# A change to a kernel

A Trainium2 kernel in Tile. Each change is traced through the code before it is run; then its result is given, and at the end why.

## The inputs

From the reference program:

~~~python
D_MODEL = 2048
BATCH = 1
SEQ = 256
DEPTH = 1
DEC_BATCH = 1
DEC_SEQ = 32
PAST_LEN = 512
CHUNK = 64
D_POOL = 1024
POOL_WINDOWS = (2, 4, 8, 16)
N_POOL_GROUPS = 4
POOL_GROUP = D_POOL // N_POOL_GROUPS
POOL_HIST = max(POOL_WINDOWS) - 1
D_SSD = 2048
SSD_HEAD_DIM = 64
SSD_HEADS = D_SSD // SSD_HEAD_DIM
SSD_GROUPS = 2
HEADS_PER_GROUP = SSD_HEADS // SSD_GROUPS
D_STATE = 128
SSD_CONV = 4
CONV_DIM = D_SSD + 2 * SSD_GROUPS * D_STATE
D_MIX = D_POOL + D_SSD
D_IN_PROJ = D_POOL + D_SSD + CONV_DIM + SSD_HEADS
D_FF = 5632
FFN_CONV = 3
EPS = 1e-6
kernel_name = "pool_ssd_hybrid_streaming_step"
_drawn_inputs = setup_inputs
def setup_inputs(seed: int = 0) -> dict:
    key = jax.random.key(seed)
    ks = jax.random.split(key, 32)
    f32 = jnp.float32
    nrm = lambda k, shape, sc: jax.random.normal(k, shape, f32) * sc
    gain = lambda k, shape: 1.0 + 0.1 * jax.random.normal(k, shape, f32)
    dt0 = jnp.exp(jax.random.uniform(ks[10], (DEPTH, SSD_HEADS), f32, np.log(1e-3), np.log(1e-1)))
    return {
        "x_prompt": nrm(ks[0], (BATCH, SEQ, D_MODEL), 1.0),
        "x_sample": nrm(ks[1], (DEC_BATCH, DEC_SEQ, D_MODEL), 1.0),
        "cache_pool": nrm(ks[2], (DEPTH, DEC_BATCH, POOL_HIST, D_POOL), 1.0),
        "state_ssd_conv": nrm(ks[3], (DEPTH, DEC_BATCH, SSD_CONV - 1, CONV_DIM), 1.0),
        "state_ssd": nrm(ks[4], (DEPTH, DEC_BATCH, SSD_HEADS, SSD_HEAD_DIM, D_STATE), 0.1),
        "state_ffn_conv": nrm(ks[5], (DEPTH, DEC_BATCH, FFN_CONV - 1, 2 * D_FF), 1.0),
        "norm_mix_pre": gain(ks[6], (DEPTH, D_MODEL)),
        "w_in": nrm(ks[7], (DEPTH, D_MODEL, D_IN_PROJ), D_MODEL ** -0.5),
        "w_pool": nrm(ks[8], (DEPTH, N_POOL_GROUPS, POOL_GROUP, POOL_GROUP), POOL_GROUP ** -0.5),
        "pool_scale": gain(ks[9], (DEPTH, D_POOL)),
        "ssd_conv_w": nrm(ks[11], (DEPTH, SSD_CONV, CONV_DIM), SSD_CONV ** -0.5),
        "ssd_conv_b": nrm(ks[12], (DEPTH, CONV_DIM), 0.02),
        "ssd_dt_bias": dt0 + jnp.log(-jnp.expm1(-dt0)),
        "ssd_a_log": jnp.log(jax.random.uniform(ks[13], (DEPTH, SSD_HEADS), f32, 1.0, 16.0)),
        "ssd_d": gain(ks[14], (DEPTH, SSD_HEADS)),
        "ssd_norm": gain(ks[15], (DEPTH, D_SSD)),
        "w_out": nrm(ks[16], (DEPTH, D_MIX, D_MODEL), D_MIX ** -0.5),
        "norm_mix_post": gain(ks[17], (DEPTH, D_MODEL)),
        "norm_ffn_pre": gain(ks[18], (DEPTH, D_MODEL)),
        "w_up": nrm(ks[19], (DEPTH, D_MODEL, 2 * D_FF), D_MODEL ** -0.5),
        "ffn_conv_w": nrm(ks[20], (DEPTH, FFN_CONV, 2 * D_FF), FFN_CONV ** -0.5),
        "ffn_conv_b": nrm(ks[21], (DEPTH, 2 * D_FF), 0.02),
        "w_down": nrm(ks[22], (DEPTH, D_FF, D_MODEL), D_FF ** -0.5),
        "norm_ffn_post": gain(ks[23], (DEPTH, D_MODEL)),
    }
def setup_inputs(seed=0):
    import zlib
    import numpy as np
    out = dict(_drawn_inputs(seed))
    spreads = {}
    factors = {'ffn_conv_b': 3.462}
    for name, (base, spread) in spreads.items():
        noise = np.random.default_rng([zlib.crc32(name.encode()), seed]).standard_normal(out[name].shape)
        drawn = base * np.exp(spread * noise) if base else spread * noise
        out[name] = __import__('jax').numpy.asarray(drawn.astype(out[name].dtype))
    for name, factor in factors.items():
        out[name] = (out[name] * factor).astype(out[name].dtype)
    return out
~~~

## The kernel

This version passes the check below. Parts that the changes do not touch are left out, as marked.

~~~python
from contextlib import ExitStack
import concourse.bass as bass
import concourse.tile as tile
from concourse import mybir
from concourse._compat import with_exitstack
from concourse.masks import make_identity
F32 = mybir.dt.float32
F32R = mybir.dt.float32r
AF = mybir.ActivationFunctionType
ALU = mybir.AluOpType
AX = mybir.AxisListType
PSUM = bass.MemoryType.PSUM
DRAM = bass.MemoryType.DRAM
P = 128
TC = {"schedule_with_timeline_sim": True}
D_MODEL = 2048
NP_ = 256
NS = 32
NT = NP_ + NS
D_POOL = 1024
D_SSD = 2048
CONV = 2560
HEADS = 32
D_FF = 5632
EPS = 1e-6
KD = D_MODEL // P
NX = D_SSD // P
NF = D_FF // P
NXC = CONV // P
NU = D_POOL // P
BLK = ((0, P), (P, P), (NP_, NS))
WINDOWS = (2, 4, 8, 16)
HALF = NF // 2
MW = 416
EVAC = 100
XS_RATE = (0, 0, 1, 0, 1, 0, 1, 0)
Z_RATE = (1, 0, 1, 1, 0, 1, 1, 0)
TAIL = NT - P
# ... lines 39 to 76 left out
):
    nc = tc.nc
    act, dve, pool, pe, sp = nc.scalar, nc.vector, nc.gpsimd, nc.tensor, nc.sync
    def rows(ap):
        return ap.rearrange("o (t p) -> (o t) p", p=P)
    def rows3(ap):
        return ap.rearrange("o r (t p) -> (o r t) p", p=P)
    def rows4(ap):
        return ap.rearrange("o b r (t p) -> (o b r t) p", p=P)
    const = ctx.enter_context(tc.tile_pool(name="const", bufs=1))
    wpool = ctx.enter_context(tc.tile_pool(name="wpool", bufs=4))
    apool = ctx.enter_context(tc.tile_pool(name="apool", bufs=16))
    bpool = ctx.enter_context(tc.tile_pool(name="bpool", bufs=20))
    acc_ps = ctx.enter_context(tc.tile_pool(name="acc_ps", bufs=5, space=PSUM))
    aux_ps = ctx.enter_context(tc.tile_pool(name="aux_ps", bufs=3, space=PSUM))
    dram = ctx.enter_context(tc.tile_pool(name="dram", bufs=1, space=DRAM))
    def aux(shape, name):
        return aux_ps.tile(shape, F32, tag="aux", name=name)
    def atile(name):
        return apool.tile([P, 2, NT], F32R, tag="a", name=name)
    def btile(name):
        return bpool.tile([P, NT], F32, tag="b", name=name)
    def split_from(a, src, scale=None):
        if scale is None:
            act.activation(a[:, 0, :], src, AF.Copy)
            dve.tensor_tensor(a[:, 1, :], src, a[:, 0, :].bitcast(F32), op=ALU.subtract)
        else:
            return (
                act.activation(a[:, 0, :], src, AF.Copy, scale=scale),
                dve.scalar_tensor_tensor(
                    a[:, 1, :], src, scale, a[:, 0, :].bitcast(F32), op0=ALU.mult, op1=ALU.subtract
                ),
            )
    ahead = [0]
    def fetch_w(view, kb, nk, c0, nc_):
        raw = wpool.tile([P, nk, nc_], F32, tag="raw", name="raw")
        with tc.high_priority(offset=ahead[0]):
            sp.dma_start(out=raw, in_=view[:, kb : kb + nk, c0 : c0 + nc_])
        return raw
    def split_w(raw, kb, nk, nc_, after=()):
        out = []
        step = min(nk, 1024 // nc_)
        for k in range(0, nk, step):
            n = min(step, nk - k)
            hi = wpool.tile([P, n, nc_], F32R, tag="hi", name="whi")
            lo = wpool.tile([P, n, nc_], F32R, tag="lo", name="wlo")
# ... lines 123 to 130 left out
    def split_narrow(raw, kb, nk, nc_, after):
        both = xin.tile([P, nk, 2, nc_], F32R, tag="both", bufs=2, name="both")
        with ExitStack() as order:
            order.enter_context(tc.high_priority(offset=ahead[0]))
            for ins in after:
                order.enter_context(tc.issue_after(ins.ins))
            act.activation(both[:, :, 0, :], raw, AF.Copy)
            dve.tensor_tensor(both[:, :, 1, :], raw, both[:, :, 0, :].bitcast(F32), op=ALU.subtract)
        return [(kb + k, both[:, k, :, :].rearrange("p r c -> p (r c)")) for k in range(nk)]
    def mm3(out, wh, wl, a, start, stop):
        pe.matmul(out, wh, a[:, 0, :], start=start, stop=False)
        pe.matmul(out, wh, a[:, 1, :], start=False, stop=False)
        pe.matmul(out, wl, a[:, 0, :], start=False, stop=stop)
    def project(view, groups, acts, ksplit, before=None, done=None, spare=(), hold=(), behind=None):
        n_all = sum(-(-w // P) for _, w in groups)
        accs = [acc_ps.tile([P, NT], F32, tag="acc", name="acc") for m in range(n_all - len(spare))]
        accs.extend(spare)
        k_first, k_last = ksplit[0][0], ksplit[-1][0] + ksplit[-1][1] - 1
        after = before(*ksplit[0]) if before else None
        for i, (kb, n) in enumerate(ksplit):
            raws = [fetch_w(view, kb, n, c0, w) for c0, w in groups]
            nxt = None
            if before and i + 1 < len(ksplit):
                nxt = before(*ksplit[i + 1])
            m0 = 0
            for raw, (c0, w) in zip(raws, groups):
                if w < P:
                    for k, both in split_narrow(raw, kb, n, w, after or ()):
                        o = accs[m0][: 2 * w, :]
                        pe.matmul(o, both, acts[k][:, 0, :], start=k == k_first, stop=False)
                        pe.matmul(o, both, acts[k][:, 1, :], start=False, stop=k == k_last)
                    continue
                parts = split_w(raw, kb, n, w, ((after or ()) if m0 else ()) + (hold if i else ()))
                for q, part in enumerate(parts):
                    for m in range(w // P):
                        c = slice(m * P, (m + 1) * P)
                        with ExitStack() as order:
                            if behind and part[-1][0] == k_last and m0 + m + 1 == n_all:
                                order.enter_context(tc.issue_after(behind[-1].ins))
                            for k, hi, lo in part:
                                mm3(accs[m0 + m], hi[:, c], lo[:, c], acts[k], k == k_first, k == k_last)
                        if done and i + 1 == len(ksplit) and q + 1 == len(parts):
                            done(m0 + m, accs[m0 + m])
                m0 += w // P
            after = nxt
        return accs
    def blocks_out(d, t, src, pool_):
        s = pool_.tile([P, NT], F32, tag="blocks", bufs=1, name="blocks")
        dve.transpose(s, src)
        dv = d[:, t * P : (t + 1) * P].rearrange("(j r) (i f) -> i r j f", r=32, f=32)
        for i in range(4):
            sp.dma_start(out=dv[i], in_=s[32 * i : 32 * (i + 1), :].rearrange("r (j f) -> r j f", f=32))
    K16 = [(0, 8), (8, 8)]
    ident = const.tile([P, P], F32, name="ident")
    make_identity(nc, ident)
    ones = const.tile([P, P], F32, name="ones")
    pool.memset(ones, 1.0)
    tri = const.tile([P, P], F32, name="tri")
# ... lines 189 to 191 left out
    eps_t = const.tile([P, 1], F32, name="eps_t")
    pool.memset(eps_t, EPS)
    warm = const.tile([P, 1], F32, name="warm")
    tc.keep_in_program_order(act.activation(warm, eps_t, AF.Copy))
    rec = const.tile([P, 16], F32, name="rec")
    for t in range(16):
        pool.memset(rec[:, t : t + 1], 1.0 / (t + 1))
    scan_one = const.tile([HEADS, NT], F32, name="scan_one")
# ... lines 200 to 202 left out
    sel = const.tile([HEADS, 2], F32, name="sel")
    pick = const.tile([HEADS, NX], F32, name="pick")
# ... lines 205 to 207 left out
    sel64 = const.tile([HEADS, 2, 64], F32, name="sel64")
    dve.tensor_copy(sel64, sel.unsqueeze(2).broadcast_to([HEADS, 2, 64]))
    NE = 4
    ebuf = []
    for i in range(NE):
        e = const.tile([P, 326], F32, name=f"ebuf{i}")
# ... lines 214 to 216 left out
    xin = start.enter_context(tc.tile_pool(name="xin", bufs=1))
    g0_in = xin.tile([KD, P], F32, name="g0_in")
    act.dma_start(out=g0_in, in_=rows(norm_mix_pre))
    pb_in = xin.tile([108, P], F32, name="pb_in")
# ... lines 221 to 224 left out
    xt = xin.tile([P, 2, D_MODEL], F32, name="xt")
    xs_ = xin.tile([NS, D_MODEL], F32, name="xs_")
    xpv = x_prompt.rearrange("o (b p) d -> p (o b) d", p=P)
    pa_in = xin.tile([124, P], F32, name="pa_in")
# ... lines 229 to 232 left out
    pc_in = xin.tile([120, P], F32, name="pc_in")
    pool.dma_start(out=pc_in, in_=rows4(cache_pool))
    hp = const.tile([HEADS, 3], F32, name="hp")
    for i, v in enumerate((ssd_dt_bias, ssd_a_log, ssd_d)):
        pool.dma_start(out=hp[:, i : i + 1], in_=v.rearrange("o h -> h o"))
    pf_in = xin.tile([NF * 2, 6, P], F32, name="pf_in")
# ... lines 239 to 243 left out
    def columns(src, n, name):
        o = const.tile([P, n], F32, name=name)
        p_ = aux([P, n], "pt")
        pe.transpose(p_, src, ident[:n, :n])
        dve.tensor_copy(o, p_)
        return o
    g_mix_pre = columns(g0_in, KD, "g0")
    xn = []
    xT = xin.tile([P, KD, NT], F32, name="xT")
    xT_d = dram.tile([P, KD, NT], F32, name="xT_d")
# ... lines 254 to 269 left out
    def parameters():
# ... lines 271 to 273 left out
        g_ffn_post = pb[:, 92:108]
        pa = columns(pa_in, 124, "pa")
        pah = const.tile([P, 100], F32, name="pah")
        act.activation(pah, pa[:, 0:100], AF.Copy, scale=0.5)
        p_scale = pa[:, 100:108]
        g_ssd = const.tile([P, NX], F32, name="g_ssd")
        act.activation(g_ssd, pa[:, 108:124], AF.Copy, scale=0.5)
        pc = columns(pc_in, 120, "pc")
        pf = const.tile([P, 6, NF * 2], F32, name="pf")
# ... lines 283 to 289 left out
    def first_in(kb, n):
        if kb == 12:
            prm.extend(parameters())
        return input_tiles(kb, n)
    win = w_in.rearrange("o (k p) c -> p (o k) c", p=P)
    O_Z, O_X = D_POOL, D_POOL + D_SSD
    O_B, O_C, O_DT = O_X + D_SSD, O_X + D_SSD + 256, O_X + CONV
# ... lines 297 to 300 left out
    ssum = xin.tile([P, 3], F32, name="ssum")
    pool.memset(ssum, 1.0)
    junk = xin.tile([P, D_MODEL], F32, name="junk")
# ... lines 304 to 306 left out
    rs = xin.tile([P, 3], F32, name="rs")
    act.activation(rs, ssum, AF.Sqrt, bias=eps_t, scale=1.0 / D_MODEL)
    dve.reciprocal(rs, rs)
    p_ = aux([P, NT], "prs")
# ... lines 311 to 314 left out
    rstd = const.tile([P, NT], F32, tag="spread", bufs=3, name="rstd")
    dve.tensor_copy(rstd, p_)
    pb, pah, g_mix_post, g_ffn_pre, g_ffn_post, pa, p_scale, g_ssd, pc, pf = prm
    start.close()
    mixer = ExitStack()
    mp = mixer.enter_context(tc.tile_pool(name="mixer", bufs=1))
    sc_stage = const.tile([P, 2, 3, NXC], F32, name="sc_stage")
    np_stage = const.tile([P, 2, 15, NU], F32, name="np_stage")
# ... lines 323 to 327 left out
    def conv_in(i, p_):
        e = ebuf[n_conv[0] % NE]
        n_conv[0] += 1
        with tc.high_priority(offset=EVAC):
            dve.tensor_tensor(e[:, 3:259], p_[:, :NP_], rstd[:, :NP_], op=ALU.mult)
            dve.tensor_tensor(e[:, 262:294], p_[:, NP_:], rstd[:, NP_:], op=ALU.mult)
        pool.tensor_copy(e[:, 259:262], hist_c[:, :, i])
        return e
    def conv_out(i, e, out):
# ... lines 337 to 339 left out
        c = mp.tile([P, 291], F32, tag="conv", bufs=2, name="conv")
# ... lines 341 to 345 left out
        th = mp.tile([P, 291], F32, tag="tanh", bufs=2, name="tanh")
# ... lines 347 to 349 left out
    v = mp.tile([HEADS, NT], F32, tag="z", bufs=4, name="v")
    dve.tensor_tensor(v, first[4][:HEADS, :], rstd[:HEADS, :], op=ALU.mult)
    v_lo = mp.tile([HEADS, NT], F32, tag="sq", bufs=2, name="v_lo")
# ... lines 353 to 357 left out
    def htile(name, n=NT, tag=None):
        return mp.tile([HEADS, n], F32, tag=tag or name, name=name, bufs={"z": 4}.get(tag, 2) if tag else 1)
# ... lines 360 to 362 left out
    act.activation(e_, e_, AF.Exp, scale=-1.0)
# ... lines 364 to 383 left out
    g = mp.tile([HEADS, 4, MW], F32, tag="m", bufs=2, name="g")[:, 0, :]
# ... lines 385 to 393 left out
    g_d = dram.tile([HEADS, MW], F32, name="g_d")
# ... lines 395 to 399 left out
    tok = mp.tile([P, 3, 2, HEADS], F32, name="tok")
    tokd = const.tile([P, 3, HEADS], F32, name="tokd")
    for b, (o, go) in enumerate(((0, 0), (P, 256), (TAIL, MW - P))):
        p_ = aux([P, 3, HEADS], "ptok")
# ... lines 404 to 413 left out
    p_ = aux([P, 2 * NX], "phv")
    pe.matmul(p_, sel64.rearrange("h r q -> h (r q)"), hv, start=True, stop=True)
    dcol = const.tile([P, 2 * NX], F32, name="dcol")
# ... lines 417 to 422 left out
    b_d = dram.tile([NT, 2 * P], F32, name="b_d")
    cbt = mp.tile([P, 2, MW], F32, name="cbt")
# ... lines 425 to 427 left out
        p_ = aux([P, MW], "pcb")
# ... lines 429 to 439 left out
    xs = []
    ready = []
    def ssd_first(q):
        gb = mp.tile([P, 4, MW], F32, tag="gb", bufs=2, name="gb")
        sp.dma_start(out=gb, in_=g_d[4 * q : 4 * q + 4, :].unsqueeze(0).broadcast_to([P, 4, MW]))
        h0 = mp.tile([P, 2 * P], F32, tag="h0", bufs=2, name="h0")
# ... lines 446 to 450 left out
        h0t = mp.tile([P, 2, P], F32, tag="h0t", bufs=2, name="h0t")
        dve.transpose(h0t.rearrange("p i c -> p (i c)"), h0)
        ce = mp.tile([P, 4, NS], F32, tag="ce", bufs=2, name="ce")
# ... lines 454 to 457 left out
    def ssd_quad(q):
# ... lines 459 to 462 left out
        xk = mp.tile([P, 3, 2 * P], F32, tag="xk", bufs=1, name="xk")
# ... lines 464 to 466 left out
        xw = mp.tile([P, 3, 2 * P], F32, tag="xw", bufs=2, name="xw")
# ... lines 468 to 471 left out
        m = mp.tile([P, 4, MW], F32, tag="m", bufs=2, name="m")
# ... lines 473 to 478 left out
        act.activation(m, m, AF.Exp, scale=-1.0)
# ... lines 480 to 501 left out
        for i in range(2):
            t = 2 * q + i
            dve.scalar_tensor_tensor(xs[t], xs[t], dcol[:, t : t + 1], ys[i], op0=ALU.mult, op1=ALU.add)
    def token_sums(p_, sq, first_, last_, pin=False):
        for b, o in enumerate((0, P, NT - P)):
            ins = pe.matmul(
                p_[:, b : b + 1], sq[:, o : o + P], ones[:, 0:1],
                start=first_ and b == 0, stop=last_ and b == 2, skip_group_check=True,
            )
            if pin:
                tc.keep_in_program_order(ins)
    def token_rstd(p_, scale, name):
        o = const.tile([P, 3], F32, tag="trs", bufs=2, name=name)
        act.activation(o, p_[:, 0:3], AF.Sqrt, bias=eps_t, scale=scale)
        dve.reciprocal(o, o)
        return o
    spread_last = []
    def spread(rs, name, pin=False, out=None):
        p_ = aux([P, NT], name) if out is None else out
        for b, (o, n) in enumerate(BLK):
            ins = pe.matmul(
                p_[:, o : o + n], rs[:, b : b + 1].broadcast_to([P, P]), ident[:, P - n :], start=True, stop=True
            )
            spread_last[:] = [ins]
            if pin:
                tc.keep_in_program_order(ins)
        return p_
    def rstd_all(sq, scale, name):
        p_ = aux([P, 4], "psum_t")
        token_sums(p_, sq, True, True)
        return spread(token_rstd(p_, scale, name), name)
    def copy_out(p_, pool_, name):
        o = pool_.tile([P, NT], F32, tag="spread", bufs=3, name=name)
        act.activation(o, p_, AF.Copy)
        return o
    def sq_add(accum, src, pool_, first_):
        if first_:
            act.activation(accum, src, AF.Square)
        else:
            q = pool_.tile([P, NT], F32, tag="sq", bufs=2, name="sq")
            act.activation(q, src, AF.Square)
            pool.tensor_tensor(accum, accum, q, op=ALU.add)
    gsum = [mp.tile([P, NT], F32, tag="gsum", bufs=2, name="gsum") for _ in range(2)]
    zs = {}
    def gate_in(t, p_):
        z = mp.tile([P, NT], F32, tag="z", bufs=4, name="z")
        with tc.high_priority(offset=EVAC):
            dve.tensor_tensor(z, p_, rstd, op=ALU.mult)
        zs[t] = z
    def gate_silu(t):
        th = mp.tile([P, NT], F32, tag="tanh", bufs=2, name="tanh_z")
        act.activation(th, zs[t], AF.Tanh, scale=0.5)
        dve.scalar_tensor_tensor(zs[t], th, 1.0, zs[t], op0=ALU.add, op1=ALU.mult)
    def gate_mul(t):
        dve.tensor_tensor(xs[t], xs[t], zs[t], op=ALU.mult)
        sq_add(gsum[t // 8], xs[t], mp, t % 8 == 0)
    def xs_evac(i, ps):
        for j in range(2):
            xs_in[2 * i + j] = conv_in(2 * i + j, ps[j])
    def xs_conv(i):
        for j in range(2):
            o = btile("xs")
            conv_out(2 * i + j, xs_in[2 * i + j], o)
            blocks_out(xs_d, 2 * i + j, o, mp)
            xs.append(o)
    xs_d = dram.tile([NT, D_SSD], F32, name="xs_d")
# ... lines 568 to 571 left out
    rg = []
    def run_quads(n):
        for _ in range(n):
            if quads and 2 * quads[0] + 1 < len(xs):
                done[0] = 2 * quads[0] + 1
                ssd_quad(quads.pop(0))
    def run_gates():
        while gates and gates[0] in zs and gates[0] <= done[0]:
            gate_mul(gates.pop(0))
# ... lines 581 to 585 left out
    for i in range(NX // 2):
# ... lines 587 to 595 left out
        if i == 4:
            assert gates[0] >= 8
            rg.append(copy_out(rstd_all(gsum[0], 0.25 / 1024, "rg0"), const, "rg0_"))
        if i > 4:
            for t in range(3 * i - 15, min(8, 3 * i - 12)):
                dve.tensor_tensor(xs[t], xs[t], rg[0], op=ALU.mult)
    run_quads(NX)
    run_gates()
    assert not gates and not quads
    def state_out(stage, n, outs, pool_):
        for s in range(2):
            p_ = aux([n, P], "pso")
            pe.transpose(p_, stage[:, s, :], ident)
            o = pool_.tile([P, P], F32, tag="so", bufs=2, name="so")
            act.activation(o[:n, :], p_, AF.Copy)
            sp.dma_start(out=outs[s], in_=o[:n, :])
    ups = [project(win, [(768, 256)], xn, K16)]
    rg.append(copy_out(rstd_all(gsum[1], 0.25 / 1024, "rg1"), const, "rg1_"))
    mixer.close()
    outp = ExitStack()
    op_ = outp.enter_context(tc.tile_pool(name="outp", bufs=1))
    ubuf = []
    for i in range(4):
        e = op_.tile([P, 350], F32, name=f"ubuf{i}")
# ... lines 620 to 625 left out
    def pool_in(i, p_):
        u = u_of[i] = ubuf[n_u[0] % 4]
        n_u[0] += 1
        with tc.high_priority(offset=EVAC):
            dve.tensor_tensor(u[:, 15:271], p_[:, :NP_], rstd[:, :NP_], op=ALU.mult)
            dve.tensor_tensor(u[:, 286:318], p_[:, NP_:], rstd[:, NP_:], op=ALU.mult)
        pool.tensor_copy(u[:, 271:286], hist_u[:, :, i])
    def pool_tile(i):
        u = u_of[i]
        w = WINDOWS[i // 2]
        pool.tensor_copy(
            np_stage[:, :, :, i], u[:, 256:350].rearrange("p (s c) -> p s c", c=47)[:, :, 0:15]
        )
        cur, k = u, 1
        while k < w:
            s = op_.tile([P, 318], F32, tag="win", bufs=3, name="win")
            dve.tensor_tensor(s[:, 2 * k - 1 :], cur[:, 2 * k - 1 : 318], cur[:, k - 1 : 318 - k], op=ALU.add)
            cur, k = s, 2 * k
        dve.scalar_tensor_tensor(
            cur[:, 15 : 14 + w], cur[:, 15 : 14 + w], float(w), rec[:, : w - 1], op0=ALU.mult, op1=ALU.mult
        )
        d = op_.tile([P, NT], F32, tag="dpool", bufs=2, name="dpool")
        dve.scalar_tensor_tensor(d[:, :NP_], cur[:, 15:271], 1.0 / w, u[:, 15:271], op0=ALU.mult, op1=ALU.subtract)
        dve.scalar_tensor_tensor(d[:, NP_:], cur[:, 286:318], 1.0 / w, u[:, 286:318], op0=ALU.mult, op1=ALU.subtract)
        a = op_.tile([P, 2, NT], F32R, tag="du", bufs=4, name="du")
        split_from(a, d)
        uin[i] = a
    wpv = w_pool.rearrange("o g (k p) c -> p (o g k) c", p=P)
    def pool_group(i):
        raw = fetch_w(wpv, 2 * i, 2, 0, 256)
        wq = split_w(raw, 0, 2, 256)[0]
        for j in range(2):
            o = acc_ps.tile([P, NT], F32, tag="acc", name="acc")
            c = slice(j * P, (j + 1) * P)
            for k, hi, lo in wq:
                mm3(o, hi[:, c], lo[:, c], uin[2 * i + k], k == 0, k == 1)
            a = op_.tile([P, 2, NT], F32R, name=f"mixp{2 * i + j}")
            split_from(a, o, p_scale[:, 2 * i + j : 2 * i + j + 1])
            mix[2 * i + j] = a
    for n, i in enumerate((3, 2, 1, 0)):
        ps = ups.pop() if n == 0 else project(win, [(256 * i, 256)], xn, K16)
        for j in range(2):
            pool_in(2 * i + j, ps[j])
        for t in range(8 + 2 * n, 10 + 2 * n):
            dve.tensor_tensor(xs[t], xs[t], rg[1], op=ALU.mult)
# ... lines 671 to 674 left out
    for t in range(NX):
        a = atile("mixs")
        split_from(a, xs[t], g_ssd[:, t : t + 1])
        mix[NU + t] = a
        if t == 3:
# ... lines 680 to 682 left out
    xT = op_.tile([P, KD, NT], F32, name="xT2")
    x1 = []
    msum = op_.tile([P, NT], F32, name="msum")
# ... lines 686 to 688 left out
    def mix_out(p_):
# ... lines 690 to 693 left out
        else:
            q = op_.tile([P, NT], F32, name=f"msq{m}")
            with tc.high_priority(offset=400):
                act.activation(q, p_, AF.Square)
            last_sq.append(q)
        if m == KD - 1:
            for i, q in enumerate(last_sq):
                token_sums(p_m, q, False, i == 1, pin=True)
        act.activation(o, p_, AF.Copy, scale=g_mix_post[:, m : m + 1])
        x1.append(o)
    btok = op_.tile([P, 2, 3, P], F32, name="btok")
    for gi in range(2):
# ... lines 706 to 709 left out
    def state_in(t, spare=False):
        if spare:
            xw, a = btile("xw_p"), btile("xw_s")
            xp, xq, h = xw[:, : 2 * P], a[:, :P], a[:, P : 2 * P]
        else:
            a = op_.tile([P, 2, NT], F32R, tag="du", bufs=4, name="xw")
            a = a.rearrange("p r c -> p (r c)").bitcast(F32)
            xp, xq, h = a[:, : 2 * P], a[:, 2 * P : 3 * P], a[:, 3 * P : 4 * P]
        c = slice(t * P, (t + 1) * P)
        w = tokd[:, :, 2 * t : 2 * t + 2]
        pool.dma_start(out=xp.rearrange("p (b c) -> p b c", b=2), in_=xs_d[:NP_, c].rearrange("(b p) c -> p b c", p=P))
        pool.dma_start(out=xq, in_=xs_d[TAIL:, c])
        pool.dma_start(out=h, in_=h0v[:, t, :])
        for x_, w_, n in ((xp, w[:, 0:2, :], 2), (xq, w[:, 2:3, :], 1)) if spare else ((a[:, : 3 * P], w, 3),):
            o = x_.rearrange("p (b r q) -> p b r q", b=n, r=2)
            dve.tensor_tensor(o, o, w_.unsqueeze(3).broadcast_to([P, n, 2, 64]), op=ALU.mult)
        dve.tensor_scalar(h, h, dcol[:, NX + t : NX + t + 1], None, op0=ALU.mult)
        return xp, xq, h
    def state_mm(t, xp, xq, h, pin=False):
        gi = t // 8
        st = acc_ps.tile([P, 2, P], F32, tag="acc", name="pst")
        for o, x_, b in ((0, xp[:, :P], 0), (0, xp[:, P:], 1), (1, xq, 2)):
            ins = pe.matmul(st[:, o, :], x_, btok[:, gi, b, :], start=b != 1, stop=b != 0)
            if pin:
                tc.keep_in_program_order(ins)
        ho = op_.tile([P, 318], F32, tag="win", bufs=3, name="ho")[:, : 2 * P].rearrange("p (r c) -> p r c", r=2)
        act.activation(ho, st, AF.Copy)
        pool.tensor_tensor(ho[:, 1, :], ho[:, 1, :], h, op=ALU.add)
        sp.dma_start(out=hpv[:, t, :], in_=ho[:, 0, :])
        sp.dma_start(out=hsv[:, t, :], in_=ho[:, 1, :])
    LATE = NX - 6
    late_in = []
    def mix_before(g):
        def hook(kb, n):
            if g == 0 and kb == 0:
                pool_group(0)
            if g == 7 and kb == 0:
                token_sums(p_m, msum, True, False)
        return hook
    for grp in ((0, 1), (2,), (3,), (4,), (5,), (6,), (7,)):
# ... lines 750 to 753 left out
        if grp[0] < 6:
            for t in range(LATE * (grp[0] - 2) // 4, LATE * (grp[0] - 1) // 4) if grp[0] else ():
                state_mm(t, *state_in(t))
        elif grp[0] == 6:
            late_in = [state_in(t, t >= LATE + 4) for t in range(LATE, NX)]
        if grp[0] == 0:
            sp.dma_start(out=xT, in_=xT_d)
            state_out(sc_stage.rearrange("p s r t -> p s (r t)"), 60, (rows4(new_sconv_p), rows4(new_sconv_s)), op_)
            state_out(np_stage.rearrange("p s r t -> p s (r t)"), 120, (rows4(new_pool_p), rows4(new_pool_s)), op_)
    rm_t = token_rstd(p_m, 1.0 / D_MODEL, "rm")
    for t in range(LATE, LATE + 2):
        state_mm(t, *late_in[t - LATE], pin=True)
    rm_p = spread(rm_t, "rm", pin=True)
    for t in range(LATE + 2, NX):
        state_mm(t, *late_in[t - LATE], pin=True)
    up_acc = [aux([P, NT], "acc_x") for _ in range(2)]
    hn = []
    late = []
    xsum = op_.tile([P, NT], F32, name="xsum")
    squares = {}
    for s in range(KD + 2):
# ... lines 775 to 779 left out
        if 0 <= s - 1 < KD:
# ... lines 781 to 790 left out
            q = xsum if t == 0 else op_.tile([P, NT], F32, tag="sq", bufs=2, name="sq")
            act.activation(q, x1[t], AF.Square)
            squares[t] = q
            hn.append(a)
        if 0 < s - 2:
            tc.keep_in_program_order(dve.tensor_tensor(xsum, xsum, squares.pop(s - 2), op=ALU.add))
    norm_2 = []
    def ffn_rstd():
        if not norm_2:
            p_r = aux([P, NT + 4], "psum_r")
            token_sums(p_r[:, NT:], xsum, True, True)
            with tc.high_priority(offset=800):
                rs = token_rstd(p_r[:, NT:], 1.0 / D_MODEL, "r2")
                norm_2.append(copy_out(spread(rs, "r2", out=p_r[:, :NT]), const, "r2_"))
        return norm_2[0]
    x1d = dram.tile([NT, D_MODEL], F32, name="x1d")
    outp.close()
    ffn = ExitStack()
    fp = ffn.enter_context(tc.tile_pool(name="ffn", bufs=1))
    wuv = w_up.rearrange("o (k p) c -> p (o k) c", p=P)
    wdv = w_down.rearrange("o (k p) c -> p (o k) c", p=P)
    fc_stage = fp.tile([P, 2, 2, 2 * NF], F32, name="fc_stage")
    nconv = [0]
    def fconv(i, p_):
        e = ebuf[nconv[0] % NE]
        nconv[0] += 1
        pool.tensor_copy(e[:, 258:260], pf[:, 4:6, i])
        r2 = ffn_rstd()
        with tc.high_priority(offset=EVAC):
            dve.tensor_tensor(e[:, 2:258], p_[:, :NP_], r2[:, :NP_], op=ALU.mult)
            dve.tensor_tensor(e[:, 260:292], p_[:, NP_:], r2[:, NP_:], op=ALU.mult)
        pool.tensor_copy(
            fc_stage[:, :, :, i], e[:, 256:324].rearrange("p (s c) -> p s c", c=34)[:, :, 0:2]
        )
        c = fp.tile([P, 290], F32, tag="fc", bufs=6, name="fc")
        act.activation(c, e[:, 0:290], AF.Identity, bias=pf[:, 3, i : i + 1], scale=pf[:, 0, i : i + 1])
        for r_ in range(1, 3):
            dve.scalar_tensor_tensor(c, e[:, r_ : r_ + 290], pf[:, r_, i : i + 1], c, op0=ALU.mult, op1=ALU.add)
        return c
    f = []
    def finish_pair(cg, cv):
        act.activation(cg, cg, AF.Silu)
        fr = fp.tile([P, NT], F32, tag="fr", bufs=2, name="fr")
        dve.tensor_tensor(fr[:, :NP_], cg[:, :NP_], cv[:, :NP_], op=ALU.mult)
        dve.tensor_tensor(fr[:, NP_:], cg[:, 258:], cv[:, 258:], op=ALU.mult)
        a = fp.tile([P, 2, NT], F32R, tag="fa", bufs=23, name="fa")
        split_from(a, fr)
        f.append(a)
    conv_ = {}
    def up(tiles, spare=()):
        each = [(kind, j0 + i) for kind, j0, n in tiles for i in range(n)]
        def out(m, p_):
            kind, j = each[m]
            conv_[kind, j] = fconv(kind * NF + j, p_)
        project(
            wuv, [(kind * D_FF + j * P, n * P) for kind, j, n in tiles], hn,
            [(0, 4), (4, 4), (8, 4), (12, 4)] if spare else K16, done=out, spare=spare,
            hold=tuple(late) if spare else (), behind=spread_last if spare else None,
        )
    def up_half(lo_, hi_):
        for j in range(lo_, hi_, 2):
            if j == 0:
                up(((0, 0, 2), (1, 0, 2), (0, 2, 2), (1, 2, 1)), up_acc)
            else:
                if j != 2:
                    up(((0, j, 2),))
                up(((1, j, 2),) if j != 2 else ((1, 3, 1),))
                for t in range(j - 2, j) if j <= KD else ():
                    blocks_out(x1d, t, x1[t], fp)
            for q in range(j, j + 2):
                finish_pair(conv_.pop((0, q)), conv_.pop((1, q)))
    part = []
    up_half(0, HALF)
    for m in range(0, KD, 2):
        for p_ in project(wdv[:, 0:HALF, :], [(m * P, 256)], f[:HALF], [(0, 8), (8, 8), (16, 6)]):
            o = btile("part")
# ... lines 867 to 869 left out
    for s, o_ in enumerate((new_fconv_p, new_fconv_s)):
        p_ = aux([2 * NF, 2, P], "pfo")
        for r_ in range(2):
            pe.transpose(p_[:, r_, :], fc_stage[:, s, r_, :], ident)
        so = fp.tile([2 * NF, 2, P], F32, tag="fso", bufs=1, name="fso")
        act.activation(so, p_, AF.Copy)
        sp.dma_start(out=o_.rearrange("o b r (t p) -> t (o b r) p", p=P), in_=so)
    f2 = f[HALF:]
    fsum = fp.tile([P, NT], F32, tag="fc", bufs=6, name="fsum")
    tc.keep_in_program_order(act.activation(warm, eps_t, AF.Sqrt))
    xr = []
    for q in range(4):
        for b in range(2):
            t = apool.tile([P, 512], F32, tag="a", name="xr")
            sp.dma_start(out=t, in_=x1d[b * P : (b + 1) * P, 512 * q : 512 * (q + 1)])
            xr.append(t)
    xr_s = apool.tile([P, 512], F32, tag="a", name="xr_s")
    for q in range(4):
        sp.dma_start(out=xr_s[NS * q : NS * (q + 1), :], in_=x1d[NP_:NT, 512 * q : 512 * (q + 1)])
    ft = [apool.tile([P, 512], F32, tag="a", name="ft") for _ in range(6)]
    ft += [bpool.tile([P, NT], F32, tag="b", name="ft3") for _ in range(2)]
    ft_s = apool.tile([P, 512], F32, tag="a", name="ft_s")
    p_f0 = aux([P, 4], "psum_f0")
    p_f1 = aux([P, 4], "psum_f1")
    fd = dram.tile([NT, D_MODEL], F32, name="fd")
    pin = tc.keep_in_program_order
    def to_tokens(t):
        blocks_out(fd, t, part[t], fp)
        q, n = t // 4, (t % 4 + 1) * P
        if t % 4 == 3 or t == KD - 3:
            c = slice(512 * q, 512 * q + n)
            for b in range(2):
                sp.dma_start(out=ft[2 * q + b][:, :n], in_=fd[b * P : (b + 1) * P, c])
            sp.dma_start(out=ft_s[NS * q : NS * (q + 1), :n], in_=fd[NP_:NT, c])
    def first_sums(sq, first_):
        pin(pe.matmul(p_f0[:, 0:1], sq[:, :P], ones[:, 0:1], start=first_, stop=not first_, skip_group_check=True))
    def other_sums(sq, first_):
        pin(pe.matmul(p_f1[:, 0:1], sq[:, P:NP_], ones[:, 0:1], start=first_, stop=False, skip_group_check=True))
        for q in range(4):
            pin(pe.matmul(
                p_f1[NS * q : NS * q + NS, 1:2], sq[:, NP_:], ones[:, 0:1],
                start=False, stop=not first_ and q == 3, skip_group_check=True,
            ))
    def factors(p_, n, name):
        o = const.tile([P, 3], F32, tag="trs", bufs=2, name=name)[:, :n]
        pin(act.activation(o, p_[:, 0:n], AF.Sqrt, bias=eps_t, scale=1.0 / D_MODEL))
        pin(dve.reciprocal(o, o))
        return o
    def down_out(t, p_):
        dve.tensor_tensor(part[t], part[t], p_, op=ALU.add)
        sq_add(fsum, part[t], fp, t == 0)
        act.activation(part[t], part[t], AF.Copy, scale=g_ffn_post[:, t : t + 1])
    n_tok = [0]
    for m in range(0, KD - 2, 2):
        def hook(kb, n):
            if m and kb == 16:
                while n_tok[0] < m:
                    to_tokens(n_tok[0])
                    n_tok[0] += 1
# ... lines 929 to 932 left out
    A, B = KD - 2, KD - 1
    K22 = [(0, 8), (8, 8), (16, 6)]
    raws = [fetch_w(wdv[:, HALF:, :], kb, n, A * P, 256) for kb, n in K22]
    def one_tile(t):
        out = []
        for (kb, n), raw in zip(K22, raws):
            out += split_w(raw[:, :, (t - A) * P : (t - A + 1) * P], kb, n, P)[0]
        return out
    p_a = acc_ps.tile([P, NT], F32, tag="acc", name="acc")
    for k, hi, lo in one_tile(A):
# ... lines 943 to 947 left out
    last = [acc_ps.tile([P, 4 * P], F32, tag="acc", name="pft") for b in range(2)] + [aux([P, 2 * P], "pft")]
    p_b = [acc_ps.tile([P, 2, n], F32, tag="acc", name="acc") for n in (NT - P, P)]
    def tile_out(t, c, p_, sq):
        with tc.high_priority(offset=400):
            dve.tensor_tensor(part[t][:, c], part[t][:, c], p_, op=ALU.add)
            act.activation(sq[:, c], part[t][:, c], AF.Square)
            act.activation(part[t][:, c], part[t][:, c], AF.Copy, scale=g_ffn_post[:, t : t + 1])
    def turn(t, b):
        c = slice((t - A) * P, (t - A + 1) * P)
        if b == 2:
            pin(pe.matmul(last[2][P - NS :, c], part[t][:, NP_:], ident, start=True, stop=True))
        else:
            pin(pe.transpose(last[b][:, 2 * P + c.start : 2 * P + c.stop], part[t][:, b * P : (b + 1) * P], ident))
    def last_mm(o, k, hi, lo, c):
        end = k == HALF - 1
        for w, r in ((hi, slice(0, 2)), (lo, 0)) if not end else ((hi, 0), (hi, 1), (lo, 0)):
            pin(pe.matmul(
                o if r == slice(0, 2) else o[:, 0, :], w, f2[k][:, r, c],
                start=k == 0 and w is hi, stop=end and w is lo, skip_group_check=True,
            ))
    def add_to(t, c, p_):
        return pin(dve.tensor_tensor(part[t][:, c], part[t][:, c], p_, op=ALU.add))
    sq = {t: fp.tile([P, NT], F32, tag="fr", bufs=2, name="fsq") for t in (A, B)}
    tile_out(A, slice(0, NT), p_a, sq[A])
    dve.tensor_tensor(fsum, fsum, sq[A], op=ALU.add)
    C1, C0 = slice(P, NT), slice(0, P)
    for k, hi, lo in wb:
        last_mm(p_b[0], k, hi, lo, C1)
        if k == 8:
            first_sums(fsum, True)
            other_sums(fsum, True)
            for b in range(3):
                turn(A, b)
            for b in range(2):
                act.activation(last[b][:, : 2 * P], ft[6 + b][:, : 2 * P], AF.Copy)
    add_to(B, C1, p_b[0][:, 1, :])
    tile_out(B, C1, p_b[0][:, 0, :], sq[B])
    for k, hi, lo in wb:
        last_mm(p_b[1], k, hi, lo, C0)
        if k == 3:
            other_sums(sq[B], False)
            rf = factors(p_f1, 2, "rf1")
        if k == 6:
            turn(B, 1)
            turn(B, 2)
            act.activation(ft_s[P - NS :, 2 * P :], last[2][P - NS :, :], AF.Copy)
    def y_out(q, b, rf):
        x = xr[2 * q + b]
        pin(dve.scalar_tensor_tensor(x, ft[2 * q + b] if q < 3 else last[b], rf, x, op0=ALU.mult, op1=ALU.add))
        pin(sp.dma_start(out=y_prompt[0][b * P : (b + 1) * P, 512 * q : 512 * (q + 1)], in_=x))
    for q in range(3):
        y_out(q, 1, rf[:, 0:1])
    pin(dve.scalar_tensor_tensor(xr_s, ft_s, rf[:, 1:2], xr_s, op0=ALU.mult, op1=ALU.add))
    pin(sp.dma_start(out=y_sample[0].rearrange("s (q c) -> q s c", q=4), in_=xr_s))
    add_to(B, C0, p_b[1][:, 1, :])
    add_to(B, C0, p_b[1][:, 0, :])
    pin(act.activation(sq[B][:, C0], part[B][:, C0], AF.Square))
    pin(act.activation(part[B][:, C0], part[B][:, C0], AF.Copy, scale=g_ffn_post[:, B : B + 1]))
    y_out(3, 1, rf[:, 0:1])
    first_sums(sq[B], False)
    p_y = acc_ps.tile([P, 512], F32, tag="acc", name="py_")
    pin(pe.matmul(p_y, ident, xr[0], start=True, stop=False))
    turn(B, 0)
    rf = factors(p_f0, 1, "rf0")
    diag = fp.tile([P, P], F32, tag="fc", bufs=6, name="diag")
    pin(dve.tensor_scalar(diag, ident, rf[:, 0:1], None, op0=ALU.mult))
    pin(pe.matmul(p_y, diag, ft[0], start=False, stop=True))
    pin(act.activation(xr[0], p_y, AF.Copy))
    y_out(1, 0, rf[:, 0:1])
    y_out(2, 0, rf[:, 0:1])
    pin(sp.dma_start(out=y_prompt[0][0:P, 0:512], in_=xr[0]))
    y_out(3, 0, rf[:, 0:1])
    ffn.close()
_INS = [
# ... lines 1022 to 1026 left out
_OUTS = [
# ... lines 1028 to 1030 left out
def kernel(**inputs):
# ... lines 1032 to 1036 left out
    for name in _INS:
        a = _np.ascontiguousarray(inputs[name])
        arrays[f"in_{name}"] = a
        args.append(nc.dram_tensor(f"in_{name}", a.shape, mybir.dt.from_np(a.dtype), kind="ExternalInput").ap())
    for i, shape in enumerate(_OUTS):
        args.append(nc.dram_tensor(f"out_{i}", shape, F32, kind="ExternalOutput").ap())
# ... lines 1043 to 1047 left out
~~~

## The check

Each version is built for the chip and then run in the instruction-level simulator with its race detector on. The run must end, and the outputs must be finite and agree with the reference within bounds. A version can fail by a data race, a semaphore race, a deadlock, NaN or inf, wrong values, a read of memory that it has not written, or a refusal by the build. The simulator fills memory that was never written with NaN and refuses most reads of bytes that still belong to an earlier tile. Tile gives a tile its slot at its first write; tiles of one tag take their slots in the order in which the code first writes them, while other ready work may be reordered; a deadlock over slots is found when the kernel is built.

## Change 1, to the kernel above

~~~diff
--- before.py
+++ after.py
@@ -33,6 +33,7 @@
 HALF = NF // 2
 MW = 416
 EVAC = 100
+SUMS_AFTER = 2
 XS_RATE = (0, 0, 1, 0, 1, 0, 1, 0)
 Z_RATE = (1, 0, 1, 1, 0, 1, 1, 0)
 TAIL = NT - P
@@ -165,7 +166,7 @@
                     for m in range(w // P):
                         c = slice(m * P, (m + 1) * P)
                         with ExitStack() as order:
-                            if behind and part[-1][0] == k_last and m0 + m + 1 == n_all:
+                            if behind and part[-1][0] == k_last and m0 + m > SUMS_AFTER:
                                 order.enter_context(tc.issue_after(behind[-1].ins))
                             for k, hi, lo in part:
                                 mm3(accs[m0 + m], hi[:, c], lo[:, c], acts[k], k == k_first, k == k_last)
@@ -515,21 +516,27 @@
         act.activation(o, p_[:, 0:3], AF.Sqrt, bias=eps_t, scale=scale)
         dve.reciprocal(o, o)
         return o
-    spread_last = []
+    sums_at = []
     def spread(rs, name, pin=False, out=None):
         p_ = aux([P, NT], name) if out is None else out
         for b, (o, n) in enumerate(BLK):
             ins = pe.matmul(
                 p_[:, o : o + n], rs[:, b : b + 1].broadcast_to([P, P]), ident[:, P - n :], start=True, stop=True
             )
-            spread_last[:] = [ins]
             if pin:
                 tc.keep_in_program_order(ins)
         return p_
-    def rstd_all(sq, scale, name):
-        p_ = aux([P, 4], "psum_t")
-        token_sums(p_, sq, True, True)
-        return spread(token_rstd(p_, scale, name), name)
+    def rstd_all(sq, scale, name, pin=False):
+        p_ = aux([P, NT], "psum_t")
+        ins = pe.matmul(p_, ones, sq, start=True, stop=True)
+        if pin:
+            tc.keep_in_program_order(ins)
+            sums_at.append(ins)
+        with tc.high_priority(offset=800 if pin else 0):
+            o = const.tile([P, NT], F32, tag="spread", bufs=3, name=name)
+            act.activation(o, p_, AF.Sqrt, bias=eps_t, scale=scale)
+            dve.reciprocal(o, o)
+        return o
     def copy_out(p_, pool_, name):
         o = pool_.tile([P, NT], F32, tag="spread", bufs=3, name=name)
         act.activation(o, p_, AF.Copy)
@@ -595,7 +602,7 @@
         run_gates()
         if i == 4:
             assert gates[0] >= 8
-            rg.append(copy_out(rstd_all(gsum[0], 0.25 / 1024, "rg0"), const, "rg0_"))
+            rg.append(rstd_all(gsum[0], 0.25 / 1024, "rg0"))
         if i > 4:
             for t in range(3 * i - 15, min(8, 3 * i - 12)):
                 dve.tensor_tensor(xs[t], xs[t], rg[0], op=ALU.mult)
@@ -610,7 +617,7 @@
             act.activation(o[:n, :], p_, AF.Copy)
             sp.dma_start(out=outs[s], in_=o[:n, :])
     ups = [project(win, [(768, 256)], xn, K16)]
-    rg.append(copy_out(rstd_all(gsum[1], 0.25 / 1024, "rg1"), const, "rg1_"))
+    rg.append(rstd_all(gsum[1], 0.25 / 1024, "rg1"))
     mixer.close()
     outp = ExitStack()
     op_ = outp.enter_context(tc.tile_pool(name="outp", bufs=1))
@@ -666,12 +673,12 @@
         ps = ups.pop() if n == 0 else project(win, [(256 * i, 256)], xn, K16)
         for j in range(2):
             pool_in(2 * i + j, ps[j])
-        for t in range(8 + 2 * n, 10 + 2 * n):
-            dve.tensor_tensor(xs[t], xs[t], rg[1], op=ALU.mult)
         if n:
             pool_tile(2 * i + 2)
             pool_tile(2 * i + 3)
             pool_group(i + 1)
+            for t in range(5 + 3 * n, min(8 + 3 * n, NX)):
+                tc.keep_in_program_order(dve.tensor_tensor(xs[t], xs[t], rg[1], op=ALU.mult))
     for t in range(NX):
         a = atile("mixs")
         split_from(a, xs[t], g_ssd[:, t : t + 1])
@@ -698,6 +705,8 @@
             last_sq.append(q)
         if m == KD - 1:
             for i, q in enumerate(last_sq):
+                if i:
+                    state_mm(LATE, *late_in[0], pin=True)
                 token_sums(p_m, q, False, i == 1, pin=True)
         act.activation(o, p_, AF.Copy, scale=g_mix_post[:, m : m + 1])
         x1.append(o)
@@ -755,13 +764,13 @@
             for t in range(LATE * (grp[0] - 2) // 4, LATE * (grp[0] - 1) // 4) if grp[0] else ():
                 state_mm(t, *state_in(t))
         elif grp[0] == 6:
-            late_in = [state_in(t, t >= LATE + 4) for t in range(LATE, NX)]
+            late_in[:] = [state_in(t, t >= LATE + 4) for t in range(LATE, NX)]
         if grp[0] == 0:
             sp.dma_start(out=xT, in_=xT_d)
             state_out(sc_stage.rearrange("p s r t -> p s (r t)"), 60, (rows4(new_sconv_p), rows4(new_sconv_s)), op_)
             state_out(np_stage.rearrange("p s r t -> p s (r t)"), 120, (rows4(new_pool_p), rows4(new_pool_s)), op_)
     rm_t = token_rstd(p_m, 1.0 / D_MODEL, "rm")
-    for t in range(LATE, LATE + 2):
+    for t in range(LATE + 1, LATE + 2):
         state_mm(t, *late_in[t - LATE], pin=True)
     rm_p = spread(rm_t, "rm", pin=True)
     for t in range(LATE + 2, NX):
@@ -795,14 +804,6 @@
         if 0 < s - 2:
             tc.keep_in_program_order(dve.tensor_tensor(xsum, xsum, squares.pop(s - 2), op=ALU.add))
     norm_2 = []
-    def ffn_rstd():
-        if not norm_2:
-            p_r = aux([P, NT + 4], "psum_r")
-            token_sums(p_r[:, NT:], xsum, True, True)
-            with tc.high_priority(offset=800):
-                rs = token_rstd(p_r[:, NT:], 1.0 / D_MODEL, "r2")
-                norm_2.append(copy_out(spread(rs, "r2", out=p_r[:, :NT]), const, "r2_"))
-        return norm_2[0]
     x1d = dram.tile([NT, D_MODEL], F32, name="x1d")
     outp.close()
     ffn = ExitStack()
@@ -815,7 +816,7 @@
         e = ebuf[nconv[0] % NE]
         nconv[0] += 1
         pool.tensor_copy(e[:, 258:260], pf[:, 4:6, i])
-        r2 = ffn_rstd()
+        r2 = norm_2[0]
         with tc.high_priority(offset=EVAC):
             dve.tensor_tensor(e[:, 2:258], p_[:, :NP_], r2[:, :NP_], op=ALU.mult)
             dve.tensor_tensor(e[:, 260:292], p_[:, NP_:], r2[:, NP_:], op=ALU.mult)
@@ -839,13 +840,18 @@
     conv_ = {}
     def up(tiles, spare=()):
         each = [(kind, j0 + i) for kind, j0, n in tiles for i in range(n)]
+        waiting = []
         def out(m, p_):
-            kind, j = each[m]
-            conv_[kind, j] = fconv(kind * NF + j, p_)
+            waiting.append((each[m], p_))
+            if not norm_2 and m == SUMS_AFTER:
+                norm_2.append(rstd_all(xsum, 1.0 / D_MODEL, "r2", pin=True))
+            while norm_2 and waiting:
+                (kind, j), p_ = waiting.pop(0)
+                conv_[kind, j] = fconv(kind * NF + j, p_)
         project(
             wuv, [(kind * D_FF + j * P, n * P) for kind, j, n in tiles], hn,
             [(0, 4), (4, 4), (8, 4), (12, 4)] if spare else K16, done=out, spare=spare,
-            hold=tuple(late) if spare else (), behind=spread_last if spare else None,
+            hold=tuple(late) if spare else (), behind=sums_at if spare else None,
         )
     def up_half(lo_, hi_):
         for j in range(lo_, hi_, 2):
@@ -889,8 +895,7 @@
     ft = [apool.tile([P, 512], F32, tag="a", name="ft") for _ in range(6)]
     ft += [bpool.tile([P, NT], F32, tag="b", name="ft3") for _ in range(2)]
     ft_s = apool.tile([P, 512], F32, tag="a", name="ft_s")
-    p_f0 = aux([P, 4], "psum_f0")
-    p_f1 = aux([P, 4], "psum_f1")
+    p_f = aux([P, 4], "psum_f")
     fd = dram.tile([NT, D_MODEL], F32, name="fd")
     pin = tc.keep_in_program_order
     def to_tokens(t):
@@ -902,17 +907,17 @@
                 sp.dma_start(out=ft[2 * q + b][:, :n], in_=fd[b * P : (b + 1) * P, c])
             sp.dma_start(out=ft_s[NS * q : NS * (q + 1), :n], in_=fd[NP_:NT, c])
     def first_sums(sq, first_):
-        pin(pe.matmul(p_f0[:, 0:1], sq[:, :P], ones[:, 0:1], start=first_, stop=not first_, skip_group_check=True))
+        pin(pe.matmul(p_f[:, 0:1], sq[:, :P], ones[:, 0:1], start=first_, stop=not first_, skip_group_check=True))
     def other_sums(sq, first_):
-        pin(pe.matmul(p_f1[:, 0:1], sq[:, P:NP_], ones[:, 0:1], start=first_, stop=False, skip_group_check=True))
+        pin(pe.matmul(p_f[:, 1:2], sq[:, P:NP_], ones[:, 0:1], start=False, stop=False, skip_group_check=True))
         for q in range(4):
             pin(pe.matmul(
-                p_f1[NS * q : NS * q + NS, 1:2], sq[:, NP_:], ones[:, 0:1],
+                p_f[NS * q : NS * q + NS, 2:3], sq[:, NP_:], ones[:, 0:1],
                 start=False, stop=not first_ and q == 3, skip_group_check=True,
             ))
-    def factors(p_, n, name):
-        o = const.tile([P, 3], F32, tag="trs", bufs=2, name=name)[:, :n]
-        pin(act.activation(o, p_[:, 0:n], AF.Sqrt, bias=eps_t, scale=1.0 / D_MODEL))
+    def factors(c, name):
+        o = const.tile([P, 3], F32, tag="trs", bufs=2, name=name)[:, c]
+        pin(act.activation(o, p_f[:, c], AF.Sqrt, bias=eps_t, scale=1.0 / D_MODEL))
         pin(dve.reciprocal(o, o))
         return o
     def down_out(t, p_):
@@ -947,6 +952,7 @@
     wb = one_tile(B)
     last = [acc_ps.tile([P, 4 * P], F32, tag="acc", name="pft") for b in range(2)] + [aux([P, 2 * P], "pft")]
     p_b = [acc_ps.tile([P, 2, n], F32, tag="acc", name="acc") for n in (NT - P, P)]
+    p_c = [aux([P, NT - P], "acc_c"), aux([P, P], "acc_c")]
     def tile_out(t, c, p_, sq):
         with tc.high_priority(offset=400):
             dve.tensor_tensor(part[t][:, c], part[t][:, c], p_, op=ALU.add)
@@ -958,13 +964,14 @@
             pin(pe.matmul(last[2][P - NS :, c], part[t][:, NP_:], ident, start=True, stop=True))
         else:
             pin(pe.transpose(last[b][:, 2 * P + c.start : 2 * P + c.stop], part[t][:, b * P : (b + 1) * P], ident))
-    def last_mm(o, k, hi, lo, c):
-        end = k == HALF - 1
-        for w, r in ((hi, slice(0, 2)), (lo, 0)) if not end else ((hi, 0), (hi, 1), (lo, 0)):
-            pin(pe.matmul(
-                o if r == slice(0, 2) else o[:, 0, :], w, f2[k][:, r, c],
-                start=k == 0 and w is hi, stop=end and w is lo, skip_group_check=True,
-            ))
+    def last_mm(r, k, hi, lo, c):
+        if k == HALF - 1:
+            for i, (w, x) in enumerate(((hi, 0), (hi, 1), (lo, 0))):
+                pin(pe.matmul(p_c[r], w, f2[k][:, x, c], start=not i, stop=i == 2))
+            return
+        o, end = p_b[r], k == HALF - 2
+        pin(pe.matmul(o, hi, f2[k][:, :, c], start=k == 0, stop=end, skip_group_check=True))
+        pin(pe.matmul(o[:, 0, :], lo, f2[k][:, 0, c], start=False, stop=end, skip_group_check=True))
     def add_to(t, c, p_):
         return pin(dve.tensor_tensor(part[t][:, c], part[t][:, c], p_, op=ALU.add))
     sq = {t: fp.tile([P, NT], F32, tag="fr", bufs=2, name="fsq") for t in (A, B)}
@@ -972,7 +979,7 @@
     dve.tensor_tensor(fsum, fsum, sq[A], op=ALU.add)
     C1, C0 = slice(P, NT), slice(0, P)
     for k, hi, lo in wb:
-        last_mm(p_b[0], k, hi, lo, C1)
+        last_mm(0, k, hi, lo, C1)
         if k == 8:
             first_sums(fsum, True)
             other_sums(fsum, True)
@@ -980,14 +987,15 @@
                 turn(A, b)
             for b in range(2):
                 act.activation(last[b][:, : 2 * P], ft[6 + b][:, : 2 * P], AF.Copy)
-    add_to(B, C1, p_b[0][:, 1, :])
-    tile_out(B, C1, p_b[0][:, 0, :], sq[B])
+    for x in range(2):
+        add_to(B, C1, p_b[0][:, x, :])
+    tile_out(B, C1, p_c[0], sq[B])
     for k, hi, lo in wb:
-        last_mm(p_b[1], k, hi, lo, C0)
-        if k == 3:
+        last_mm(1, k, hi, lo, C0)
+        if k == 5:
             other_sums(sq[B], False)
-            rf = factors(p_f1, 2, "rf1")
-        if k == 6:
+            rf = factors(slice(1, 3), "rf1")
+        if k == 8:
             turn(B, 1)
             turn(B, 2)
             act.activation(ft_s[P - NS :, 2 * P :], last[2][P - NS :, :], AF.Copy)
@@ -999,18 +1007,19 @@
         y_out(q, 1, rf[:, 0:1])
     pin(dve.scalar_tensor_tensor(xr_s, ft_s, rf[:, 1:2], xr_s, op0=ALU.mult, op1=ALU.add))
     pin(sp.dma_start(out=y_sample[0].rearrange("s (q c) -> q s c", q=4), in_=xr_s))
-    add_to(B, C0, p_b[1][:, 1, :])
-    add_to(B, C0, p_b[1][:, 0, :])
+    for x in range(2):
+        add_to(B, C0, p_b[1][:, x, :])
+    add_to(B, C0, p_c[1])
     pin(act.activation(sq[B][:, C0], part[B][:, C0], AF.Square))
-    pin(act.activation(part[B][:, C0], part[B][:, C0], AF.Copy, scale=g_ffn_post[:, B : B + 1]))
     y_out(3, 1, rf[:, 0:1])
     first_sums(sq[B], False)
     p_y = acc_ps.tile([P, 512], F32, tag="acc", name="py_")
     pin(pe.matmul(p_y, ident, xr[0], start=True, stop=False))
+    rf = factors(slice(0, 1), "rf0")
+    pin(act.activation(part[B][:, C0], part[B][:, C0], AF.Copy, scale=g_ffn_post[:, B : B + 1]))
     turn(B, 0)
-    rf = factors(p_f0, 1, "rf0")
     diag = fp.tile([P, P], F32, tag="fc", bufs=6, name="diag")
-    pin(dve.tensor_scalar(diag, ident, rf[:, 0:1], None, op0=ALU.mult))
+    pin(act.activation(diag, ident, AF.Copy, scale=rf[:, 0:1]))
     pin(pe.matmul(p_y, diag, ft[0], start=False, stop=True))
     pin(act.activation(xr[0], p_y, AF.Copy))
     y_out(1, 0, rf[:, 0:1])
~~~

### Trace

1. Hunks, in order.
   - `SUMS_AFTER = 2` is new, and `project` now adds the `behind` edge for `m0 + m > SUMS_AFTER`.
   - `spread_last` becomes `sums_at`. `rstd_all` becomes one `ones` matmul into a [128, 288] aux tile, with Sqrt and reciprocal into a const tile of tag `spread`.
   - The two `rg` calls lose `copy_out`.
   - The `rg[1]` multiplies move under `if n:` with range `5 + 3n .. min(8 + 3n, 16)`.
   - `mix_out` issues `state_mm(LATE, ...)` between two `token_sums`. `late_in[:]` is assigned in place, and the later loop starts at `LATE + 1`.
   - `ffn_rstd` is removed. `fconv` reads `norm_2[0]`, and `up` defers with `waiting`.
   - `p_f0`/`p_f1` become one `p_f` with columns 0, 1 and 2. `factors` takes a slice.
   - `p_c` adds two aux tiles. `last_mm` sends k = 21 there, and the adds become three per range.
   - The sums move to k == 5 and the turns to k == 8. The tail is reordered, and `diag` is made on ACT.

2. `rstd_all`: `pe.matmul(p_, ones, sq)` gives ones.T @ sq, so every output partition holds the column sum over 128 partitions. N is 288 fp32, or 1152 bytes, inside one 2 KiB bank. `ones` is a const tile set by `pool.memset`. The old path computed the same sum per token, then `Sqrt(scale * s + eps)`, a reciprocal and a broadcast. The new one applies these to the broadcast sum. The tail layout also agrees: column n is token n, as `xs[t]` and `r2[:, NP_:]` expect. Values match apart from rounding.

3. Does tag `spread` (bufs 3) have room? First writes are `rstd`, rg0, rg1, the `rm_` copy and r2, five as before. `rstd` is last read by `pool_in`, before the `rm_` copy, and rg0 by the multiplies of `xs[0..7]`, long before r2. The slots free, with no cycle.

4. Is every `xs[8..15]` scaled once? n=1 gives range(8, 11), n=2 gives range(11, 14), and n=3 gives range(14, 16). That is eight tiles, each once. The `split_from(a, xs[t], ...)` loop follows the whole n loop. The pinned DVE multiplies allocate nothing, and their inputs come from earlier code, so the pins cannot wait on later work.

5. `mix_out` at m = 15: part of it is left out, but the printed branch runs at `m == KD - 1`, and x1 grows by one tile per call, so that is in group 7. `late_in` was filled at `grp[0] == 6`. `late_in[0]` is `state_in(10, False)`, a `du` tile. Tiles t = 10..13 take the four `du` slots, and 14 and 15 use `btile`. Heads tiles emitted: 10 in `mix_out`, 11 by `range(LATE + 1, LATE + 2)`, 12..15 after the spread. None is missing or doubled.

6. Can this `state_mm` break the open sum in `p_m`, or starve for a slot? `pst` is an `acc` tile and never shares a bank with `p_m`, so its `start` clears no bit of `p_m`. Group 7 holds one accumulator for its single 256-wide pair's two halves each, two in all, and group 6's two are freed by their `AF.Copy`. Five slots suffice. The pinned PE order is sums of `last_sq[0]`, state 10, sums of `last_sq[1]`. The last waits only for an ACT Square of an already accumulated tile. No PE instruction later in that order feeds an earlier one.

7. `up` with `spare`: seven outputs m = 0..6, in groups of width 256, 256, 256, 128. With n = 4 and width 256 `step` is 4, so each wide split has one part. In the last trip (kb = 12) `done(0)` and `done(1)` only append to `waiting`. `done(2)` traces the pinned sum matmul, fills `norm_2` and drains three fconvs. At m = 3, `behind` is non-empty since `sums_at.append(ins)` has run, and the matmuls for k = 12..15 get the edge. m = 3..6 drain at once. Later `up` calls find `norm_2` filled. `conv_` has (0,0),(1,0),(0,1),(1,1) before the first `finish_pair`.

8. Could that edge close a loop? Sums need `xsum`, which needs the squares of x1, which need `rm_p` and the earlier residual work. None needs m = 3..6 of the last chunk. Aux slots: `rm_p`, `up_acc` twice, then `psum_t` wants `rm_p`'s slot. The readers of `rm_p` are in the hn work, which the kb = 12 matmuls already require. Seven `fc` tiles precede `finish_pair` against bufs 6. The seventh waits for the pair (0,0),(1,0), whose instructions depend on none of the seventh's, and nothing there is pinned.

9. `xsum` belongs to `outp`, closed before `up` runs. Does any `ffn` tile take its bytes before the read? The first fp writes are in `fconv` (`fc_stage`, `c`). Because of `waiting`, each is traced after `rstd_all(xsum, ...)`. The weight tiles before it come from `wpool`. The read precedes every possible overwriter in program order, so it depends on none of them, and the `ffn` pool waits for all users of the released pool whose bytes it takes.

10. `p_f` in one bank. At k == 8, `first_sums(fsum, True)` has start on column 0 with M = 128, clearing the bank's bits in all four quadrants. Then `p_f[:, 1:2]` with start False finds clear bits and overwrites. The four 32-partition writes to column 2 do the same, each in its own quadrant. In the second pass all are start False and the bits are set, so they add. No second start occurs before `first_sums(sq[B], False)`. The Trainium skill's PSUM page allows groups in disjoint columns under one `first_mm`, which is this form.

11. Does ACT's read of columns 1:3 collide with PE on column 0? The final `first_sums` writes the same bank, but the tile is one tensor and Tile serializes same-bank pairs on two engines. `factors(slice(1, 3))` yields prompt block 1 in `rf[:, 0:1]` and the sample in `rf[:, 1:2]`, as used. `y_out(3, 1, ...)` precedes the rebinding of `rf`, and `y_out(1, 0, ...)` follows it.

12. `last_mm`: for k = 0..20, hi times both halves goes into [P, 2, n] (320 or 256 columns) and lo times half 0 into row 0. k = 20 has stop on the hi matmul and then another accumulating one. `last_mm` has no effect on bits by the PSUM page, and `skip_group_check=True` is kept. k = 21 puts three products into `p_c[r]`, widths 160 and 128, first start and last stop. Sum: two p_b rows plus p_c equals the former total. DVE takes at most one PSUM input in each `tensor_tensor`; `part` is in SBUF.

13. Aux slots at the end, by first write: `p_f`, `last[2]` (k == 8), `p_c[0]` (k = 21, first loop), `p_c[1]` (k = 21, second loop). Four tiles on three slots: is this a deadlock? `p_c[0]` is read only by `tile_out(B, C1, ...)`, needing matmuls already issued. The second loop's k == 5 sums depend on that same result, so the slot is free before `p_c[1]` asks. In `acc`, `p_a`, `p_b[0]`, two `last` and `p_b[1]` fill five, and `p_y` takes `p_a`'s slot, free since `tile_out(A, ...)`.

14. Tail: Square reads `part[B][:, C0]` before the Copy scales it in place, and `turn(B, 0)` follows that Copy. ACT takes `scale=rf[:, 0:1]` as a [128, 1] operand, the form `split_from` uses; `diag` is SBUF fp32. `turn(B, 1)` at k == 8 follows the C1 scaling in trace order. `last[0]` columns 384..511 are written before `y_out(3, 0, ...)`.

15. Removed names: printed uses of `ffn_rstd`, `spread_last`, `p_f0` and `p_f1` are all replaced. Whether an unseen line uses one cannot be told and is not assumed. The riskiest new access is `p_c[1]` on a full aux tag, closed by the read in `tile_out(B, C1, p_c[0], sq[B])`. Next is the shared `p_f` bank, closed by the single start. No fault was found, so the forecast is a pass.

Verdict before the run: it passes the check (chance of passing: 88 in 100).

### Result

The version passed the check. It also gave the right result on a Trainium2 chip.

## Why change 1 passed

A near version deadlocked:

~~~text
DeadlockException: Deadlock detected!
Tile acc_c_15435 (needed by I-15496, InstMatmult from kernel.py::971) is waiting for a slot of tag 'aux' of pool 'aux_ps' (bufs=3); all of that tag's slots are held by pft_15432, psum_f0_14018, psum_f1_14019.
If the tiles on a line above must be live at the same time, raise bufs= for their tag or give some of them another tag.
  line 1053, in kernel: with tile.TileContext(nc, **TC) as tc:
~~~

From that version to this one:

~~~diff
--- before.py
+++ after.py
@@ -896,6 +896,5 @@
     ft += [bpool.tile([P, NT], F32, tag="b", name="ft3") for _ in range(2)]
     ft_s = apool.tile([P, 512], F32, tag="a", name="ft_s")
-    p_f0 = aux([P, 4], "psum_f0")
-    p_f1 = aux([P, 4], "psum_f1")
+    p_f = aux([P, 4], "psum_f")
     fd = dram.tile([NT, D_MODEL], F32, name="fd")
     pin = tc.keep_in_program_order
@@ -909,15 +908,15 @@
             sp.dma_start(out=ft_s[NS * q : NS * (q + 1), :n], in_=fd[NP_:NT, c])
     def first_sums(sq, first_):
-        pin(pe.matmul(p_f0[:, 0:1], sq[:, :P], ones[:, 0:1], start=first_, stop=not first_, skip_group_check=True))
+        pin(pe.matmul(p_f[:, 0:1], sq[:, :P], ones[:, 0:1], start=first_, stop=not first_, skip_group_check=True))
     def other_sums(sq, first_):
-        pin(pe.matmul(p_f1[:, 0:1], sq[:, P:NP_], ones[:, 0:1], start=first_, stop=False, skip_group_check=True))
+        pin(pe.matmul(p_f[:, 1:2], sq[:, P:NP_], ones[:, 0:1], start=False, stop=False, skip_group_check=True))
         for q in range(4):
             pin(pe.matmul(
-                p_f1[NS * q : NS * q + NS, 1:2], sq[:, NP_:], ones[:, 0:1],
+                p_f[NS * q : NS * q + NS, 2:3], sq[:, NP_:], ones[:, 0:1],
                 start=False, stop=not first_ and q == 3, skip_group_check=True,
             ))
-    def factors(p_, n, name):
-        o = const.tile([P, 3], F32, tag="trs", bufs=2, name=name)[:, :n]
-        pin(act.activation(o, p_[:, 0:n], AF.Sqrt, bias=eps_t, scale=1.0 / D_MODEL))
+    def factors(c, name):
+        o = const.tile([P, 3], F32, tag="trs", bufs=2, name=name)[:, c]
+        pin(act.activation(o, p_f[:, c], AF.Sqrt, bias=eps_t, scale=1.0 / D_MODEL))
         pin(dve.reciprocal(o, o))
         return o
@@ -996,5 +995,5 @@
         if k == 5:
             other_sums(sq[B], False)
-            rf = factors(p_f1, 2, "rf1")
+            rf = factors(slice(1, 3), "rf1")
         if k == 8:
             turn(B, 1)
@@ -1017,5 +1016,5 @@
     p_y = acc_ps.tile([P, 512], F32, tag="acc", name="py_")
     pin(pe.matmul(p_y, ident, xr[0], start=True, stop=False))
-    rf = factors(p_f0, 1, "rf0")
+    rf = factors(slice(0, 1), "rf0")
     pin(act.activation(part[B][:, C0], part[B][:, C0], AF.Copy, scale=g_ffn_post[:, B : B + 1]))
     turn(B, 0)
~~~

The tightest place is tag `aux` of `aux_ps`, bufs=3. Four tiles are first written near the end: `p_f` and `last[2]` at k == 8, `p_c[0]` at k = 21 of the first loop, and `p_c[1]` at k = 21 of the second. `p_f = aux([P, 4], "psum_f")` leaves the third slot for `p_c[0]`. `tile_out(B, C1, p_c[0], sq[B])` frees it before `p_c[1]` needs it.

The near version had two sum tiles. Its message names `psum_f0`, `psum_f1` and `pft` as holders and an `acc_c` tile, likely `p_c[0]`, as the waiter. None could be freed. `factors(p_f1, 2, "rf1")` needs `sq[B]`, which needs `p_c[0]`. `p_f0` is read still later, and `last[2]` is read only after k == 8 of the pinned second loop. The rule is in the message: a tag's live tiles cannot exceed its slots.

Merging the sums also has to respect the accumulate bits. The Trainium skill's PSUM page lets groups share a bank when only the first matmul issued there clears the bits and the columns are disjoint. `first_sums(fsum, True)` is that matmul, and `other_sums` keeps `start=False` on columns 1 and 2.

The trace in hindsight. The forecast was right. Step 13 decided it, with four `aux` tiles on three slots and `p_c[0]` freed before `p_c[1]`; step 10 closed the shared bank. Step 15 called `p_c[1]` the riskiest, while the near version's message likely names `p_c[0]`; the trace did not say that merging `p_f0` and `p_f1` is what gives that tile its slot. Steps 5 and 6 rest partly on left-out lines of `mix_out`, and step 8 on left-out readers of `rm_p`. The pass settles the slot doubts there and in step 3. The correct chip result agrees with steps 10 and 12 on the accumulate bits.

To carry over. When a change adds PSUM tiles to a full tag under pinned order, count the tiles live at each first write and, where they fill the tag, check that at least one holder's last read does not depend on the new tile. When sums are merged into one bank to free a slot, check, in each quadrant of it that they write, for a single clearing matmul, issued first, and disjoint columns.
